# A change to a kernel

A Trainium2 kernel in Tile. Each change is traced through the code before it is run; then its result is given, and at the end why.

## The inputs

From the reference program:

~~~python
D_MODEL = 2048
BATCH = 1
SEQ = 256
DEPTH = 1
GRID_W = 64
WIN_H = 8
WIN_W = 16
Q_BLOCK = 128
HEAD_DIM = 128
NA_WIDTH = D_MODEL // 2
NA_HEADS = NA_WIDTH // HEAD_DIM
SSM_WIDTH = D_MODEL // 4
SSM_CH = 16
SSM_GROUPS = SSM_WIDTH // SSM_CH
SSM_STATE = 64
MEM_WIDTH = D_MODEL // 4
MEM_HEADS = 4
MEM_HEAD_DIM = MEM_WIDTH // MEM_HEADS
N_MEM = 256
MIX_WIDTH = NA_WIDTH + SSM_WIDTH + MEM_WIDTH
IN_WIDTH = 3 * NA_WIDTH + SSM_WIDTH + MEM_WIDTH
D_FF = 4 * D_MODEL
EPS = 1e-6
DT_MIN = 1e-3
DT_MAX = 1e-1
LAM_RE_MAX = -1e-4
kernel_name = "hybrid_natten_s5_memory_block"
_first_inputs = setup_inputs
_narrow_inputs = setup_inputs
~~~

The reference program's inputs, by name, type and shape:

~~~text
x: float32 [1, 256, 2048]
mem: float32 [1, 256, 2048]
norm_mix_pre: float32 [1, 2048]
w_in: float32 [1, 2048, 4096]
na_rpb: float32 [1, 8, 15, 31]
ssm_lam_re: float32 [1, 2, 32, 64]
ssm_lam_im: float32 [1, 2, 32, 64]
ssm_log_dt: float32 [1, 2, 32]
ssm_b_re: float32 [1, 2, 32, 64, 16]
ssm_b_im: float32 [1, 2, 32, 64, 16]
ssm_c_re: float32 [1, 2, 32, 16, 64]
ssm_c_im: float32 [1, 2, 32, 16, 64]
ssm_d: float32 [1, 32, 16]
w_glu: float32 [1, 512, 512]
b_glu: float32 [1, 512]
mem_norm: float32 [1, 2048]
w_mem_kv: float32 [1, 2048, 1024]
out_norm_na: float32 [1, 1024]
out_norm_ssm: float32 [1, 512]
out_norm_mem: float32 [1, 512]
w_out: float32 [1, 2048, 2048]
norm_mix_post: float32 [1, 2048]
norm_mlp_pre: float32 [1, 2048]
w_ff1: float32 [1, 2048, 8192]
w_ff2: float32 [1, 8192, 2048]
norm_mlp_post: float32 [1, 2048]
~~~

## The kernel

This version passes the check below. Parts that the changes do not touch are left out, as marked.

~~~python
import math
from contextlib import ExitStack
import numpy as np
import concourse.bass as bass
import concourse.tile as tile
from concourse import mybir
from concourse._compat import with_exitstack
from concourse.masks import make_identity
F32 = mybir.dt.float32
F32R = mybir.dt.float32r
I32 = mybir.dt.int32
AF = mybir.ActivationFunctionType
ALU = mybir.AluOpType
AX = mybir.AxisListType
PSUM = bass.MemoryType.PSUM
S = 256
D = 2048
KT = D // 128
DFF = 4 * D
GRID_W = 64
WIN_H = 8
WIN_W = 16
NAH = 8
MEMH = 4
EPS = 1e-6
LAM_RE_MAX = -1e-4
SCALE = 128 ** -0.5
MASKED = -3.0e38
CH = 8
G1 = 14
HALF = DFF // 2 // 128
GLU_AT = 4
V_PRE, V_MEM, V_NA, V_SSM, V_MO, V_POST, V_MLP, V_BGLU, V_D, NV = 0, 16, 32, 40, 44, 48, 64, 80, 84, 88
def plan():
    p = []
    def k_outer(m, cols, rows=KT):
        for k in range(rows):
            p.extend((m, k, c) for c in cols)
    def out_outer(m, cols, ks):
        for c in cols:
            p.extend((m, k, c) for k in ks)
# ... lines 42 to 68 left out
def stream(mats):
    p = plan()
    out = np.empty((len(p) // CH, 128, CH, 128), np.float32)
    flat = {n: w.reshape(w.shape[0] // 128, 128, w.shape[1] // 128, 128) for n, w in mats.items()}
    for i, (m, k, c) in enumerate(p):
        out[i // CH, :, i % CH, :] = flat[m][k, :, c, :]
    return out.reshape(len(p) // CH, 128, CH * 128)
@with_exitstack
def hybrid_kernel(ctx: ExitStack, tc: tile.TileContext, A: dict, out: bass.AP, dbg=None):
    nc = tc.nc
    ctx.enter_context(tc.manual_schedule())
    mult, add, sub = ALU.mult, ALU.add, ALU.subtract
    V, G, ACT, PE = nc.vector, nc.gpsimd, nc.scalar, nc.tensor
    const = ctx.enter_context(tc.tile_pool(name="const", bufs=1))
    wpool = ctx.enter_context(tc.tile_pool(name="wpool", bufs=3))
    small = ctx.enter_context(tc.tile_pool(name="small", bufs=4))
    ps = ctx.enter_context(tc.tile_pool(name="ps", bufs=1, space=PSUM))
    def acc():
        return ps.tile([128, 512], F32, name="acc", tag="acc", bufs=4)
    def att():
        return ps.tile([128, 512], F32, name="att", tag="att", bufs=2)
    def big():
        return ps.tile([128, 1024], F32, name="big", tag="big", bufs=1)
    def tt(eng, o, a, b, op):
        eng.tensor_tensor(o, a, b, op=op)
    def stt(o, a, s, b, op0, op1):
        V.scalar_tensor_tensor(o, a, s, b, op0=op0, op1=op1)
    def ts(o, a, s1, op0, s2=None, op1=None, eng=None):
        if op1 is None:
            (eng or V).tensor_scalar(o, a, s1, None, op0=op0)
        else:
            (eng or V).tensor_scalar(o, a, s1, s2, op0=op0, op1=op1)
    def act(o, i, f=AF.Copy, **kw):
        ACT.activation(o, i, f, **kw)
    def split(h, l, src, g):
        act(h, src, AF.Copy, scale=g)
        stt(l, src, g, h.bitcast(F32), mult, sub)
    vecs = const.tile([128, NV], F32, name="vecs")
    ACT.dma_start(vecs, A["vecs"])
    lam = const.tile([128, 3, 32], F32, name="lam")
    ACT.dma_start(lam, A["lam"])
    ident = const.tile([128, 128], F32, name="ident")
    make_identity(nc, ident)
    ones = const.tile([128, 2], F32, name="ones")
    G.memset(ones, 1.0)
    def col(base, i=0):
        return vecs[:, base + i:base + i + 1]
    tasks = []
    room = [0.0, 0.0]
    TICK, CAP = 2600.0, 5000.0
    def dv(n, k=1):
        return k * (100 + 1.04 * n)
    def pl(n, k=1):
        return k * (130 + 2.25 * n)
    def spawn(gen, pri=1):
        i = sum(1 for t in tasks if t[0] <= pri)
        tasks.insert(i, (pri, gen))
        return gen
    def live(gen):
        return any(t[1] is gen for t in tasks)
    def step(gen):
        try:
            c = next(gen) or ()
            d, p, e = (tuple(c) + (0, 0, 0))[:3]
            room[0] += e - d
            room[1] += e - p
        except StopIteration:
            tasks[:] = [t for t in tasks if t[1] is not gen]
    def tick(d, p):
        room[0] = min(room[0] + TICK - d, CAP)
        room[1] = min(room[1] + TICK - p, CAP)
        for _, g in list(tasks):
            if room[0] <= 0 or room[1] <= 0:
                break
            step(g)
    def drain(g):
        while live(g):
            for _, t in list(tasks):
                step(t)
    def wait_for(g):
        while live(g):
            yield ()
    wsrc = A["w"]
    NCHUNK = wsrc.shape[0]
    AHEAD, PREF = 2, 3
    before_dma, before_conv = {}, {}
    pool_share = [False]
    on_pool = {}
# ... lines 157 to 159 left out
        cur, pos = -1, CH
        nd = nv = 0
    def w_dma(upto):
        while W.nd <= min(upto, NCHUNK - 1):
            c = W.nd
            for f in before_dma.pop(c, ()):
                f()
            W.raw[c] = wpool.tile([128, CH * 128], F32, name="wraw", tag="wraw", bufs=3)
            nc.sync.dma_start(W.raw[c], wsrc[c])
            W.nd += 1
    def w_conv(upto):
        while W.nv <= min(upto, NCHUNK - 1):
            c = W.nv
            w_dma(c)
            for f in before_conv.pop(c, ()):
                f()
            h = wpool.tile([128, CH * 128], F32R, name="wh", tag="wh", bufs=3)
            l = wpool.tile([128, CH * 128], F32R, name="wl", tag="wl", bufs=3)
            r = W.raw.pop(c)
            n = CH * 128
            cuts = [0, 256, n] if c == 0 else [0, n]
            on_pool[c] = pool_share[0] and room[1] > 2300.0 and room[0] < 3000.0
            for a, b in zip(cuts, cuts[1:]):
                act(h[:, a:b], r[:, a:b])
                tt(G if on_pool[c] else V, l[:, a:b], r[:, a:b], h[:, a:b].bitcast(F32), sub)
            W.con[c] = (h, l)
            W.nv += 1
            w_dma(c + PREF)
    def take(n):
        if W.pos == CH:
            if W.cur >= 0:
                del W.con[W.cur]
            W.cur += 1
            W.pos = 0
            w_conv(W.cur + AHEAD)
            if W.cur > 0:
                tick(0.0 if on_pool.get(W.cur + AHEAD) else 1200.0, 2400.0 if on_pool.get(W.cur + AHEAD) else 0.0)
        h, l = W.con[W.cur]
        a, b = W.pos * 128, (W.pos + n) * 128
        W.pos += n
        return h[:, a:b], l[:, a:b]
    def mm3(o, wh, wl, xh, xl, start, stop):
        PE.matmul(o, wh, xh, start=start, stop=False, skip_group_check=True)
        PE.matmul(o, wh, xl, start=False, stop=False, skip_group_check=True)
        PE.matmul(o, wl, xh, start=False, stop=stop, skip_group_check=True)
    def mm_tok(o, fh, fl, wh, wl, start, stop):
        PE.matmul(o, fh, wh, start=start, stop=False, skip_group_check=True)
        PE.matmul(o, fh, wl, start=False, stop=False, skip_group_check=True)
        PE.matmul(o, fl, wh, start=False, stop=stop, skip_group_check=True)
    def rms(srcs, inv, name, bank=att, bcast=True):
        p = bank()
        for t in range(2):
            for i, s in enumerate(srcs):
                PE.matmul(p[:, t:t + 1], s[:, t * 128:(t + 1) * 128], ones[:, 0:1], start=(i == 0),
                          stop=(i == len(srcs) - 1), skip_group_check=True)
        v = small.tile([128, 2], F32, name="rv", tag="rv")
        ts(v, p[:, 0:2], inv, mult, EPS, add)
        r = const.tile([128, 2], F32, name="rs_" + name)
        rsqrt(r, v)
        yield 2200, 0, 400
        if not bcast:
            return r, None
        yield ()
        b = const.tile([128, 256], F32, name="rb_" + name, tag="rb", bufs=3)
        for t in range(2):
            PE.matmul(p[:, 256 + t * 128:256 + (t + 1) * 128], r[:, t:t + 1].to_broadcast([128, 128]), ident,
                      start=True, stop=True, skip_group_check=True)
        act(b, p[:, 256:512])
        yield 0, 0, 400
        return r, b
    def run(g):
        while True:
            try:
                next(g)
            except StopIteration as e:
                return e.value
    def rsqrt(r, v):
        h = small.tile([128, 2], I32, name="rh", tag="rh")
        y = small.tile([128, 2], F32, name="ry", tag="ry")
        t = small.tile([128, 2], F32, name="rt", tag="rt")
        ts(h, v.bitcast(I32), 1, ALU.logical_shift_right)
        ts(y.bitcast(I32), h, -1.0, mult, 1597463007.0, add)
        for i in range(4):
            tt(V, t, y, y, mult)
            tt(V, t, t, v, mult)
            ts(t, t, -0.5, mult, 1.5, add)
            tt(V, r if i == 3 else y, y, t, mult)
    A1 = ExitStack()
    A2 = ExitStack()
    a1 = A1.enter_context(tc.tile_pool(name="a1", bufs=1, side="left"))
    a2 = A2.enter_context(tc.tile_pool(name="a2", bufs=1, side="right"))
    xH = a1.tile([128, KT, 256], F32R, name="xH", tag="x16", bufs=2)
    xL = a1.tile([128, KT, 256], F32R, name="xL", tag="x16", bufs=2)
    xst, mst = {}, {}
    sums = {}
    def stage_in(store, src, k0, k1):
        q = k0 // 4
        if q not in store:
            store[q] = a1.tile([128, 4, 256], F32, name="xst", tag="xst", bufs=2)
        nc.sync.dma_start(store[q][:, k0 - 4 * q:k1 - 4 * q, :], src[:, k0:k1, :])
    def sumsq(name, src, eng=None, **kw):
        if name not in sums:
            sums[name] = a1.tile([128, 256], F32, name="sum_" + name, tag="sums", bufs=2)
            act(sums[name], src, AF.Square, **kw)
            return
        q = a1.tile([128, 256], F32, name="sq", tag="sq", bufs=2)
        act(q, src, AF.Square, **kw)
        tt(G, sums[name], sums[name], q, add)
    def x_prep(k):
        src = xst[k // 4][:, k % 4, :]
        split(xH[:, k, :], xL[:, k, :], src, col(V_PRE, k))
        sumsq("x", src)
    memS = {}
    def m_prep(k):
        src = mst[k // 4][:, k % 4, :]
        m = a1.tile([128, 2, 256], F32R, name="memS", tag="asb", bufs=4)
        memS[k] = m
        split(m[:, 0, :], m[:, 1, :], src, col(V_MEM, k))
        sumsq("m", src)
    for k0, k1 in ((0, 1), (1, 2), (2, 4), (4, 8), (8, 12), (12, 16)):
        before_dma.setdefault(k0, []).append(lambda k0=k0, k1=k1: stage_in(xst, A["xT"], k0, k1))
    for k0 in range(0, 16, 4):
# ... lines 282 to 286 left out
    def t32(name):
        return const.tile([128, 32], F32, name=name)
    lr, th, r2, lbr, lbi, cfr, cfi = (t32(n) for n in ("lr", "th", "r2", "lbr", "lbi", "cfr", "cfi"))
    pw = const.tile([128, 7, 2, 32], F32, name="pw")
    def s32(name):
        return small.tile([128, 32], F32, name=name, tag=name, bufs=1)
    def exp32(o, x):
        t, n, r, p = s32("et"), s32("en"), s32("er"), s32("ep")
        ni = small.tile([128, 32], I32, name="eni", tag="eni", bufs=1)
# ... lines 296 to 306 left out
    def lam_task():
        LR, LI, LD = lam[:, 0, :], lam[:, 1, :], lam[:, 2, :]
# ... lines 309 to 388 left out
    def idx(ut, d):
        return slice(ut * 8 + d * 4, ut * 8 + d * 4 + 4)
    bpad, cpad = {}, {}
    def load_b(ut):
        bpad[ut] = a2.tile([128, 2, 2, 4, 32], F32, name="bpad", tag="bpad", bufs=1)
        nc.sync.dma_start(bpad[ut], A["b"][:, ut])
    def load_c(ut):
        cpad[ut] = a2.tile([128, 2, 2, 4, 32], F32, name="cpad", tag="cpad", bufs=1)
        nc.sync.dma_start(cpad[ut], A["c"][:, ut])
    W1, W1T, CC, TAB, HH = {}, {}, {}, {}, {}
    TABOK, units = set(), []
    def bc4(x, d, ut):
        return x[:, idx(ut, d)][:, :, None].to_broadcast([128, 4, 32])
    def prep_b(ut):
        load_b(ut)
        w = W1[ut] = a2.tile([128, 2, 2, 4, 64], F32, name="W1", tag="W1", bufs=1)
        b = bpad[ut]
        for d in range(2):
            ob = w[:, d, :, :, 32:64] if d == 0 else w[:, d, :, :, 0:32]
            ol = w[:, d, :, :, 0:32] if d == 0 else w[:, d, :, :, 32:64]
            t = a2.tile([128, 2, 4, 32], F32, name="pt", tag="pt", bufs=1)
            for (o, s, r_, i_) in ((ob, b[:, d], cfr, cfi), (ol, ob, lbr, lbi)):
                tt(V, t, s, bc4(i_, d, ut)[:, None].to_broadcast([128, 2, 4, 32]), mult)
                tt(V, o, s, bc4(r_, d, ut)[:, None].to_broadcast([128, 2, 4, 32]), mult)
                tt(V, o[:, 0], o[:, 0], t[:, 1], sub)
                tt(V, o[:, 1], o[:, 1], t[:, 0], add)
                yield 2 * dv(256) + 2 * dv(128),
        yield ()
        wt = W1T[ut] = a2.tile([128, 2, 2, 2, 128], F32, name="W1T", tag="W1T", bufs=2)
        for d in range(2):
            p = att()
            for c in range(2):
                for h in range(2):
                    PE.transpose(p[:, (2 * c + h) * 128:(2 * c + h + 1) * 128],
                                 w[:, d, c, 2 * h:2 * h + 2, :].rearrange("p a b -> p (a b)"), ident)
            act(wt[:, d].rearrange("p a b c -> p (a b c)"), p)
            yield 0, 0, 440
    def prep_c(ut):
        load_c(ut)
        c = cpad[ut]
        cc = CC[ut] = a2.tile([128, 2, 2, 2, 4, 32], F32, name="CC", tag="CC", bufs=1)
        for d in range(2):
            C, L = cc[:, d, 0], cc[:, d, 1]
            G.tensor_copy(C[:, 0], c[:, d, 0])
            ts(C[:, 1], c[:, d, 1], -1.0, mult, 0.0, add, eng=G)
            t = a2.tile([128, 2, 4, 32], F32, name="pt2", tag="pt2", bufs=1)
            tt(G, t, C, bc4(lbi, d, ut)[:, None].to_broadcast([128, 2, 4, 32]), mult)
            tt(G, L, C, bc4(lbr, d, ut)[:, None].to_broadcast([128, 2, 4, 32]), mult)
            tt(G, L[:, 0], L[:, 0], t[:, 1], add)
            tt(G, L[:, 1], L[:, 1], t[:, 0], sub)
            yield 0, 1000 + 2 * pl(256) + 2 * pl(128)
    BD = const.tile([128, 2, 128], F32, name="BD")
    G.memset(BD, 0.0)
    def k0(ut):
        p = att()
        w, cc = W1[ut], CC[ut]
        for d in range(2):
            for q in range(4):
                b = (32, 64) if d == 0 else (0, 32)
                for c in range(2):
                    PE.matmul(p[32 * q:32 * q + 32, d * 32:d * 32 + 32], w[:, d, c, q, b[0]:b[1]],
                              cc[:, d, 0, c, q, :], start=(c == 0), stop=(c == 1), skip_group_check=True,
                              tile_position=(0, 32 * q))
        for q in range(4):
            r = slice(32 * q, 32 * q + 32)
            act(BD[r, :, r], p[r, 0:64].rearrange("p (a b) -> p a b", a=2))
        stt(BD, ident[:, None, :].to_broadcast([128, 2, 128]), col(V_D, ut), BD, mult, add)
    def table(ut, d):
        T = TAB[ut, d] = a2.tile([128, 2, 4, 128], F32, name="tab", tag="tab", bufs=2)
        t = a2.tile([128, 2, 4, 64], F32, name="tabt", tag="tabt", bufs=1)
        G.memset(T[:, 0, :, 0:1], 1.0)
        G.memset(T[:, 1, :, 0:1], 0.0)
        for l in range(7):
            k = 1 << l
            def p(c):
                return pw[:, l, c, idx(ut, d)][:, None, :, None].to_broadcast([128, 2, 4, k])
            E, O = T[:, :, :, 0:k], T[:, :, :, k:2 * k]
            tt(G, t[:, :, :, 0:k], E, p(1), mult)
            tt(G, O, E, p(0), mult)
            tt(G, O[:, 0], O[:, 0], t[:, 1, :, 0:k], sub)
            tt(G, O[:, 1], O[:, 1], t[:, 0, :, 0:k], add)
            if l in (3, 4, 5):
                yield 0, {3: 2800, 4: 1200, 5: 2200}[l]
        yield 0, 4100
        TABOK.add((ut, d))
    uT = a2.tile([128, 4, 256], F32, name="uT")
    U2 = a2.tile([128, 8, 128], F32, name="U2")
    def unit(ut, d):
        X = big()
        X5 = X.rearrange("p (h c s m) -> p h c s m", h=2, c=2, s=2)
        for c in range(2):
            for q in range(4):
                h = 64 * (q % 2)
                PE.matmul(X5[:, q % 2, c, q // 2, :], W1T[ut][h:h + 64, d, c, q // 2, :], U2[h:h + 64, 2 * ut + q // 2, :],
                          start=True, stop=True, skip_group_check=True)
        T = TAB[ut, d]
        AB = a2.tile([128, 2, 2, 512], F32, name="AB", tag="AB", bufs=2)
        a, b = AB[:, 0], AB[:, 1]
        a4 = a.rearrange("p c (q m) -> p c q m", q=4)
        b4 = b.rearrange("p c (q m) -> p c q m", q=4)
        for c in range(2):
            Xc = X5[:, :, c].rearrange("p h s m -> p s h m")
            tt(V, a4[:, c].rearrange("p (s h) m -> p s h m", s=2), Xc,
               T[:, 0].rearrange("p (s h) m -> p s h m", s=2), mult)
            tt(V, b4[:, c].rearrange("p (s h) m -> p s h m", s=2), Xc,
               T[:, 1].rearrange("p (s h) m -> p s h m", s=2), mult)
        yield dv(512, 4), 0, 1750
        tt(V, a[:, 0], a[:, 0], b[:, 1], add if d == 0 else sub)
        tt(V, a[:, 1], a[:, 1], b[:, 0], sub if d == 0 else add)
        yield dv(512, 2),
        for q in range(4):
            i = ut * 8 + d * 4 + q
            for c in range(2):
                z = a[:, c, q * 128:(q + 1) * 128]
                if d:
                    z = z[:, ::-1]
                V.tensor_tensor_scan(z, r2[:, i:i + 1].to_broadcast([128, 128]), z, 0.0, op0=mult, op1=add)
            if q == 1:
                yield dv(130, 4),
        yield dv(130, 4),
        Hd = HH[ut, d] = a2.tile([128, 2, 4, 128], F32, name="H", tag="H", bufs=2)
        tt(V, Hd, a4, T[:, 0][:, None].to_broadcast([128, 2, 4, 128]), mult)
        tt(G, b4, a4, T[:, 1][:, None].to_broadcast([128, 2, 4, 128]), mult)
        units.append(1)
        yield dv(1024), pl(1024)
        tt(G, Hd[:, 0], Hd[:, 0], b4[:, 1], sub if d == 0 else add)
        tt(G, Hd[:, 1], Hd[:, 1], b4[:, 0], add if d == 0 else sub)
        yield 0, pl(512, 2)
    yg = a2.tile([128, 4, 256], F32, name="yg")
    yHL = {}
    def ssm_out(ut):
        p = att()
        for i in range(2):
            PE.matmul(p[:, i * 128:(i + 1) * 128], BD[:, i, :], uT[:, ut, i * 128:(i + 1) * 128], start=(i == 0),
                      stop=False, skip_group_check=True)
        for i in range(2):
            for d in range(2):
                lam_c = (d == 0) == (i == 0)
                for c in range(2):
                    for q in range(4):
                        o0, h0, n = (0, 0, 128) if not lam_c else (1, 0, 127) if d == 0 else (0, 1, 127)
                        PE.matmul(p[32 * q:32 * q + 32, i * 128 + o0:i * 128 + o0 + n],
                                  CC[ut][:, d, 1 if lam_c else 0, c, q, :], HH[ut, d][:, c, q, h0:h0 + n],
                                  start=False, stop=(d == 1 and c == 1), skip_group_check=True,
                                  tile_position=(0, 32 * q))
        y = a2.tile([128, 256], F32, name="gy", tag="gy", bufs=1)
        t = a2.tile([128, 256], F32, name="gt", tag="gt", bufs=1)
        act(y, p[:, 0:256])
        act(t, p[:, 0:256], AF.Square)
        yield 0, 0, 2500
        ts(t, t, 0.044715, mult, 1.0, add, eng=G)
        tt(G, t, t, y, mult)
        act(t, t, AF.Tanh, scale=math.sqrt(2.0 / math.pi))
        yield 0, pl(256, 2)
        stt(yg[:, ut, :], t, 1.0, y, add, mult)
        if dbg:
            dbg(f"y{ut}", y)
        yield dv(256),
    ssm_done = []
    def tab_task():
        for n in range(8):
            while n - len(units) >= 2:
                yield ()
            yield from table(n // 2, n % 2)
    def ssm_task():
        yield from prep_b(0)
        while not ssm_done:
            yield ()
        for ut in range(4):
            yield from prep_c(ut)
            for d in range(2):
                while (ut, d) not in TABOK:
                    yield ()
                yield from unit(ut, d)
                if d == 0:
                    k0(ut)
                    yield 500, 0, 600
            nx = prep_b(ut + 1) if ut < 3 else iter(((), ()))
            for c in (next(nx), next(nx)):
                yield c
            yield from ssm_out(ut)
            yield from nx
        yield from ssm_fin()
    def ssm_fin():
        yHL["H"] = a2.tile([128, 4, 256], F32R, name="yH", tag="AB", bufs=2)
        yHL["L"] = a2.tile([128, 4, 256], F32R, name="yL", tag="AB", bufs=2)
        half = const.tile([128, 1], F32, name="half")
        V.memset(half, 0.5)
        for ut in range(4):
            split(yHL["H"][:, ut, :], yHL["L"][:, ut, :], yg[:, ut, :], half)
            yield dv(256),
    def att_task(qk, vt, bias, hl, name, gcol):
        q, k = qk[:, 0, :], qk[:, 1, :]
        yield ()
        p = att()
        for t in range(2):
            PE.matmul(p[:, t * 256:(t + 1) * 256], q[:, t * 128:(t + 1) * 128], k, start=True, stop=True,
                      skip_group_check=True)
        P = a1.tile([128, 2, 256], F32, name="P", tag="asb", bufs=4)
        Pf = P.rearrange("p a b -> p (a b)")
        if bias is None:
            ts(Pf, p, -SCALE, mult)
        else:
            stt(Pf, p, -SCALE, bias.rearrange("p a b -> p (a b)"), mult, sub)
        mn = small.tile([128, 2], F32, name="mn", tag="mn")
        sm = small.tile([128, 2], F32, name="sm", tag="sm")
        V.tensor_reduce(mn, P, axis=AX.X, op=ALU.min)
        for t in range(2):
            act(P[:, t, :], P[:, t, :], AF.Exp, bias=mn[:, t:t + 1], scale=-1.0, accum_out=sm[:, t:t + 1])
        V.reciprocal(sm, sm)
        for t in range(2):
            ts(P[:, t, :], P[:, t, :], sm[:, t:t + 1], mult)
        yield 2 * dv(512) + 700, 0, 860
        yield ()
        p = att()
        for kt in range(2):
            for t in range(2):
                PE.transpose(p[:, kt * 256 + t * 128:kt * 256 + (t + 1) * 128], P[:, t, kt * 128:(kt + 1) * 128],
                             ident)
        PT = a1.tile([128, 2, 256], F32, name="PT", tag="asb", bufs=4)
        act(PT.rearrange("p a b -> p (a b)"), p)
        yield 0, 0, 440
        p = att()
        for kt in range(2):
            PE.matmul(p[:, 0:256], vt[:, kt, :], PT[:, kt, :], start=(kt == 0), stop=(kt == 1),
                      skip_group_check=True)
        if gcol is None:
            act(hl, p[:, 0:256])
        else:
            split(hl[0], hl[1], p[:, 0:256], gcol)
        sumsq(name, p[:, 0:256])
        yield dv(256) if gcol is not None else 0, pl(256), 860
    def first():
        yield from lam_task()
        spawn(tab_task(), 8)
        yield from ssm_task()
    st = spawn(first(), 9)
    st_rx = {}
    def rx_task():
        yield ()
        st_rx["t"], st_rx["b"] = yield from rms([sums["x"]], 1.0 / D, "x", acc)
    pu = big()
    pq = [att(), att()]
    def g0out(o):
        return pu[:, o * 256:(o + 1) * 256] if o < 4 else pq[(o - 4) // 2][:, (o % 2) * 256:(o % 2) * 256 + 256]
    for k in range(KT):
        if k == 14:
            rx = spawn(rx_task(), pri=1)
        for o in range(8):
            wh, wl = take(1)
            mm3(g0out(o), wh, wl, xH[:, k, :], xL[:, k, :], start=(k == 0 and o % 2 == 0), stop=(k == KT - 1))
    qkm = a1.tile([128, MEMH, 2, 256], F32, name="qkm")
    drain(rx)
    def g0_evac():
        b = st_rx["b"]
        tt(V, uT, pu.rearrange("p (a b) -> p a b", a=4), b[:, None, :].to_broadcast([128, 4, 256]), mult)
        for j in range(2):
            tt(V, qkm[:, 2 * j:2 * j + 2, 0, :], pq[j].rearrange("p (a b) -> p a b", a=2),
               b[:, None, :].to_broadcast([128, 2, 256]), mult)
        yield dv(1024) + dv(512, 2),
        for q in range(4):
            for i in range(2):
# ... lines 651 to 663 left out
    def rm_task():
        yield ()
        st_rx["mt"], st_rx["mb"] = yield from rms([sums["m"]], 1.0 / D, "m")
    pk = [acc(), acc()]
    pv = [acc(), acc()]
    def mem_k(k):
        for o in range(4):
            wh, wl = take(1)
            m = memS[k]
            mm3(pk[o // 2][:, (o % 2) * 256:(o % 2) * 256 + 256], wh, wl, m[:, 0, :], m[:, 1, :],
                start=(k == 0 and o % 2 == 0), stop=(k == KT - 1))
    def mem_v(k):
        wh, wl = take(4)
        m = memS[k]
        for t in range(2):
            s = slice(t * 128, (t + 1) * 128)
            mm_tok(pv[t], m[:, 0, s], m[:, 1, s], wh, wl, start=(k == 0), stop=(k == KT - 1))
# ... lines 681 to 692 left out
    mixm = a1.tile([128, 2, MEMH, 256], F32R, name="mixm")
    yna = a1.tile([128, NAH, 256], F32, name="yna")
    rsX, rbX = st_rx["t"], st_rx["b"]
    memt = []
    vm = a1.tile([128, 2, 512], F32, name="v", tag="v", bufs=2)
# ... lines 698 to 702 left out
    def mem_task():
        for h in range(MEMH):
            yield from att_task(qkm[:, h], vm[:, :, h * 128:(h + 1) * 128], None, (mixm[:, 0, h, :], mixm[:, 1, h, :]),
                                "mo", col(V_MO, h))
        r, b = yield from rms([sums["mo"]], 1.0 / 512, "mo")
        st_rx["mo"] = b
# ... lines 709 to 711 left out
    def load_bias(h):
        biasT[h] = a1.tile([128, 2, 256], F32, name="bias", tag="xst", bufs=2)
        nc.sync.dma_start(biasT[h], A["bias"][h])
    for g in range(2):
# ... lines 716 to 721 left out
        vt = a1.tile([128, 2, 512], F32, name="v", tag="v", bufs=2)
        for t in range(2):
            act(vt[:, t, :], pv2[t], AF.Copy, scale=rsX[:, t:t + 1])
        for h in range(4 * g, 4 * g + 4):
# ... lines 726 to 732 left out
            qk = a1.tile([128, 2, 256], F32, name="qk", tag="qk", bufs=2)
# ... lines 734 to 738 left out
    acc1 = a1.tile([128, 16, 256], F32, name="acc1", tag="x16", bufs=2)
    mixn = a1.tile([128, 2, NAH, 256], F32R, name="mixn", tag="x16", bufs=2)
    def na_fin():
        for h in range(NAH):
            yield from wait_for(naT[h])
            split(mixn[:, 0, h, :], mixn[:, 1, h, :], yna[:, h, :], col(V_NA, h))
            yield dv(256),
        r, b = yield from rms([sums["na"]], 1.0 / 1024, "na")
        st_rx["na"] = b
    nf = spawn(na_fin(), pri=1)
    def pair2(ap, o):
        return ap[:, o:o + 2, :].rearrange("p a b -> p (a b)")
    for o in range(0, 16, 2):
        pp = acc()
# ... lines 753 to 761 left out
    def glu():
# ... lines 763 to 769 left out
        def fin():
            hb = const.tile([128, 4], F32, name="hb")
            ts(hb, vecs[:, V_BGLU:V_BGLU + 4], 0.5, mult)
            g4 = const.tile([128, 4], F32, name="g4")
            ts(g4, vecs[:, V_SSM:V_SSM + 4], 0.25, mult)
            for o in range(4):
                t = a2.tile([128, 256], F32, name="gt", tag="gt", bufs=1)
# ... lines 777 to 783 left out
            mixs["H"] = a2.tile([128, 4, 256], F32R, name="mixsH", tag="AB", bufs=2)
            mixs["L"] = a2.tile([128, 4, 256], F32R, name="mixsL", tag="AB", bufs=2)
            for o in range(4):
                tt(V, yg[:, o, :], yg[:, o, :], b, mult)
                split(mixs["H"][:, o, :], mixs["L"][:, o, :], yg[:, o, :], g4[:, o:o + 1])
                yield dv(256, 2),
            if dbg:
                dbg("ys", yg.rearrange("p a b -> p (a b)"))
        return spawn(fin(), pri=1)
    gl = None
    for o in range(0, 16, 2):
        if o == 2 * GLU_AT:
            drain(st)
            gl = glu()
        pp = acc()
        for j in range(2):
            for k in range(8):
                wh, wl = take(1)
                mm3(pp[:, j * 256:(j + 1) * 256], wh, wl, mixn[:, 0, k, :], mixn[:, 1, k, :], start=(k == 0),
                    stop=(k == 7))
        t = a1.tile([128, 2, 256], F32, name="wt", tag="asb", bufs=4)
        tt(V, t, pp.rearrange("p (a b) -> p a b", a=2), st_rx["na"][:, None, :].to_broadcast([128, 2, 256]), mult)
        tt(G, acc1[:, o:o + 2, :], acc1[:, o:o + 2, :], t, add)
    drain(gl)
    pool_share[0] = False
    last = []
    s2 = a1.tile([128, 2, 256], F32, name="s2")
    for o in range(0, 16, 2):
        pp = acc()
        for j in range(2):
            for k in range(4):
                wh, wl = take(1)
                mm3(pp[:, j * 256:(j + 1) * 256], wh, wl, mixs["H"][:, k, :], mixs["L"][:, k, :], start=(k == 0),
                    stop=(k == 3))
        a = acc1[:, o:o + 2, :]
        tt(V, a, pp.rearrange("p (a b) -> p a b", a=2), a, add)
        if o == 0:
            act(s2, a, AF.Square)
        else:
            q = a1.tile([128, 2, 256], F32, name="sq2", tag="asb", bufs=4)
            act(q, a, AF.Square)
            if o < 14:
                tt(G, s2, s2, q, add)
            else:
                last.append(q)
        for j in range(2):
            if o < 14:
                act(acc1[:, o + j, :], acc1[:, o + j, :], AF.Copy, scale=col(V_POST, o + j))
    A2.close()
    B = ExitStack()
    bp = B.enter_context(tc.tile_pool(name="bp", bufs=1, side="right"))
    x1 = bp.tile([128, KT, 256], F32, name="x1")
    for k in range(0, KT, 4):
        nc.sync.dma_start(x1[:, k:k + 4, :], A["xT"][:, k:k + 4, :])
    hH = bp.tile([128, KT, 256], F32R, name="hH")
    hL = bp.tile([128, KT, 256], F32R, name="hL")
    q = last[0]
    r1, b1 = run(rms([s2[:, 0, :], s2[:, 1, :], q[:, 0, :], q[:, 1, :]], 1.0 / D, "r1"))
    for j in (14, 15):
        act(acc1[:, j, :], acc1[:, j, :], AF.Copy, scale=col(V_POST, j))
    if dbg:
        dbg("m1", acc1.rearrange("p a b -> p (a b)"))
    def h_prep(k):
        t = acc1[:, k, :]
        tt(V, t, t, b1, mult)
        tt(V, x1[:, k, :], x1[:, k, :], t, add)
        split(hH[:, k, :], hL[:, k, :], x1[:, k, :], col(V_MLP, k))
    for k in range(3):
        h_prep(k)
    pg = [acc() for _ in range(4)] + [att(), att()] + [big()]
    def g1out(o):
        return (pg[o // 2] if o < 12 else pg[6])[:, (o % 2) * 256:(o % 2) * 256 + 256]
    for k in range(KT):
        if 0 < k < KT - 2:
            h_prep(k + 2)
        for o in range(G1):
            wh, wl = take(1)
            mm3(g1out(o), wh, wl, hH[:, k, :], hL[:, k, :], start=(k == 0 and o % 2 == 0), stop=(k == KT - 1))
    A1.close()
    C = ExitStack()
    cp = C.enter_context(tc.tile_pool(name="cp", bufs=1, side="left"))
    fH = cp.tile([128, HALF, 256], F32R, name="fH", tag="fH")
    fL = cp.tile([128, HALF, 256], F32R, name="fL", tag="fL")
    x1t = cp.tile([128, 2, D], F32, name="x1t")
    facc = cp.tile([128, 2, D], F32, name="facc")
    g3t = {}
    def load_g3(o):
        g3t[o] = cp.tile([128, 512], F32, name="g3", tag="g3", bufs=2)
        nc.sync.dma_start(g3t[o], A["g3"][:, o * 512:(o + 1) * 512].to_broadcast([128, 512]))
    fs = small.tile([128, 2, 4], F32, name="fs", bufs=1)
    def f_evac(src, o):
        r = cp.tile([128, 512], F32, name="fr", tag="fr", bufs=2)
        f = cp.tile([128, 512], F32, name="ff", tag="ff", bufs=2)
        act(r, src, AF.Relu)
        tt(V, f, r, r, mult)
        act(pair2(fH, o), r, AF.Square)
        tt(V, pair2(fL, o), f, pair2(fH, o).bitcast(F32), sub)
    def g1_evac():
        for o in range(0, G1, 2):
            src = pg[o // 2][:, 0:512]
            f_evac(src, o)
            yield dv(512, 2),
    s3 = cp.tile([128, 256], F32, name="s3")
    def x1_task():
        for k in range(KT):
            if k == 0:
                act(s3, x1[:, 0, :], AF.Square)
            else:
                q = cp.tile([128, 256], F32, name="sq3", tag="sq3", bufs=1)
# ... lines 893 to 902 left out
        rt, _ = yield from rms([s3], 1.0 / D, "r2", bcast=False)
        st_rx["r2"] = rt
    ge = spawn(g1_evac(), 2)
    for half in range(2):
# ... lines 907 to 920 left out
        for o in range(4):
            po = [acc(), acc()]
            for k in range(HALF):
                wh, wl = take(4)
                for t in range(2):
                    s = slice(t * 128, (t + 1) * 128)
                    mm_tok(po[t], fH[:, k, s], fL[:, k, s], wh, wl, start=(k == 0), stop=(k == HALF - 1))
            c = slice(o * 512, (o + 1) * 512)
            if half == 1:
                load_g3(o)
            for t in range(2):
                if half == 0:
                    act(facc[:, t, c], po[t])
                else:
                    tt(V, facc[:, t, c], po[t], facc[:, t, c], add)
                    q = cp.tile([128, 512], F32, name="ff", tag="ff", bufs=2)
                    act(q, facc[:, t, c], AF.Square, accum_out=fs[:, t, o:o + 1])
                    if o < 3:
                        tt(G, facc[:, t, c], facc[:, t, c], g3t[o][:, :], mult)
        if half == 0:
            fH = cp.tile([128, HALF, 256], F32R, name="fH", tag="fH")
            fL = cp.tile([128, HALF, 256], F32R, name="fL", tag="fL")
    rt = st_rx["r2"]
    r22, r24, v, r = (small.tile([128, 2], F32, name=n, bufs=1) for n in ("r22", "r24", "fv", "fr2"))
    tt(V, r22, rt, rt, mult)
    tt(V, r24, r22, r22, mult)
    V.tensor_reduce(v, fs, axis=AX.X, op=add)
    tt(V, v, v, r24, mult)
    ts(v, v, 1.0 / D, mult, EPS, add)
    rsqrt(r, v)
    tt(V, r, r, r22, mult)
    o, c = 3, slice(3 * 512, 4 * 512)
    for t in range(2):
        tt(V, facc[:, t, c], facc[:, t, c], g3t[o][:, :], mult)
    for t in range(2):
        for o in range(4):
            c = slice(o * 512, (o + 1) * 512)
            stt(facc[:, t, c], facc[:, t, c], r[:, t:t + 1], x1t[:, t, c], mult, add)
            if o % 2:
                c2 = slice((o - 1) * 512, (o + 1) * 512)
                nc.sync.dma_start(out[t, :, c2], facc[:, t, c2])
    C.close()
    B.close()
PERM = np.concatenate([np.arange(0, S, 2), np.arange(1, S, 2)])
def arrange(inputs):
    I = {k: np.asarray(v) for k, v in inputs.items()}
    f = lambda n: I[n][0]
    def fmajor(a):
        return np.ascontiguousarray(a.T.reshape(KT, 128, a.shape[0]).transpose(1, 0, 2))
    def cols(v):
        return v.reshape(-1, 128).T
    A = {}
    A["w"] = stream({n: f(n) for n in ("w_in", "w_mem_kv", "w_glu", "w_out", "w_ff1", "w_ff2")})
    A["xT"] = fmajor(I["x"][0][PERM])
    A["memT"] = fmajor(I["mem"][0])
    A["vecs"] = np.ascontiguousarray(np.concatenate(
        [cols(f(n)) for n in ("norm_mix_pre", "mem_norm", "out_norm_na", "out_norm_ssm", "out_norm_mem",
                              "norm_mix_post", "norm_mlp_pre", "b_glu")] + [cols(f("ssm_d").reshape(-1))], axis=1))
    A["g3"] = np.ascontiguousarray(f("norm_mlp_post").reshape(1, D))
    def per_state(v):
        return v.reshape(2, 4, 4, 2, 64).transpose(3, 4, 1, 0, 2).reshape(128, 32)
    ldt = np.broadcast_to(f("ssm_log_dt")[:, :, None], (2, 32, 64))
    A["lam"] = np.ascontiguousarray(np.stack([per_state(f("ssm_lam_re")), per_state(f("ssm_lam_im")), per_state(ldt)],
                                             axis=1))
    def blocks(re, im):
        z = np.zeros((2, 64, 4, 2, 2, 4, 2, 16), np.float32)
        for c, a in enumerate((re, im)):
            a = a.reshape(2, 4, 4, 2, 64, 16).transpose(3, 4, 1, 0, 2, 5)
            for j in range(2):
                z[j, :, :, :, c, :, j, :] = a[j]
        return z.reshape(128, 4, 2, 2, 4, 32)
# ... lines 992 to 1006 left out
def kernel(**inputs):
# ... lines 1008 to 1011 left out
    A = {k[3:-5]: nc.dram_tensor(k, v.shape, mybir.dt.from_np(v.dtype), kind="ExternalInput").ap()
         for k, v in arrays.items()}
    out = nc.dram_tensor("out_0_dram", (2, 128, D), F32, kind="ExternalOutput").ap()
# ... lines 1015 to 1020 left out
~~~

## The check

Each version is built for the chip and then run in the instruction-level simulator with its race detector on. The run must end, and the outputs must be finite and agree with the reference within bounds. A version can fail by a data race, a semaphore race, a deadlock, NaN or inf, wrong values, a read of memory that it has not written, or a refusal by the build. The simulator fills memory that was never written with NaN and refuses most reads of bytes that still belong to an earlier tile. Tile gives a tile its slot at its first write; tiles of one tag take their slots in the order in which the code first writes them, while other ready work may be reordered; a deadlock over slots is found when the kernel is built.

## Change 1, to the kernel above

~~~diff
--- before.py
+++ after.py
@@ -103,14 +103,24 @@
     def split(h, l, src, g):
         act(h, src, AF.Copy, scale=g)
         stt(l, src, g, h.bitcast(F32), mult, sub)
+    BD = const.tile([128, 2, 128], F32, name="BD")
+    V.memset(BD, 0.0)
+    dummy = small.tile([128, 2], F32, name="dummy", bufs=1)
+    act(dummy, BD[:, 0, 0:2], AF.Exp)
     vecs = const.tile([128, NV], F32, name="vecs")
-    ACT.dma_start(vecs, A["vecs"])
+    nc.sync.dma_start(vecs, A["vecs"])
     lam = const.tile([128, 3, 32], F32, name="lam")
     ACT.dma_start(lam, A["lam"])
+    def keep_warm(p, n):
+        for _ in range(n):
+            PE.matmul(p[:, 0:128], BD[:, 0, :], BD[:, 1, :], start=True, stop=True, skip_group_check=True)
+    keep_warm(acc(), 18)
     ident = const.tile([128, 128], F32, name="ident")
     make_identity(nc, ident)
     ones = const.tile([128, 2], F32, name="ones")
     G.memset(ones, 1.0)
+    mhalf = const.tile([128, 2], F32, name="mhalf")
+    G.memset(mhalf, -0.5)
     def col(base, i=0):
         return vecs[:, base + i:base + i + 1]
     tasks = []
@@ -193,7 +203,7 @@
             W.pos = 0
             w_conv(W.cur + AHEAD)
             if W.cur > 0:
-                tick(0.0 if on_pool.get(W.cur + AHEAD) else 1200.0, 2400.0 if on_pool.get(W.cur + AHEAD) else 0.0)
+                tick(0.0 if on_pool.get(W.cur + AHEAD) else 1800.0 if W.cur < 32 else 1200.0, 2400.0 if on_pool.get(W.cur + AHEAD) else 0.0)
         h, l = W.con[W.cur]
         a, b = W.pos * 128, (W.pos + n) * 128
         W.pos += n
@@ -206,7 +216,7 @@
         PE.matmul(o, fh, wh, start=start, stop=False, skip_group_check=True)
         PE.matmul(o, fh, wl, start=False, stop=False, skip_group_check=True)
         PE.matmul(o, fl, wh, start=False, stop=stop, skip_group_check=True)
-    def rms(srcs, inv, name, bank=att, bcast=True):
+    def rms(srcs, inv, name, bank=att, bcast=True, root=None, copy=True):
         p = bank()
         for t in range(2):
             for i, s in enumerate(srcs):
@@ -215,15 +225,20 @@
         v = small.tile([128, 2], F32, name="rv", tag="rv")
         ts(v, p[:, 0:2], inv, mult, EPS, add)
         r = const.tile([128, 2], F32, name="rs_" + name)
-        rsqrt(r, v)
-        yield 2200, 0, 400
+        (root or rsqrt)(r, v)
+        yield 2700, 0, 400
         if not bcast:
             return r, None
-        yield ()
-        b = const.tile([128, 256], F32, name="rb_" + name, tag="rb", bufs=3)
+        if copy:
+            yield ()
+            yield ()
+        p = bank()
         for t in range(2):
             PE.matmul(p[:, 256 + t * 128:256 + (t + 1) * 128], r[:, t:t + 1].to_broadcast([128, 128]), ident,
                       start=True, stop=True, skip_group_check=True)
+        if not copy:
+            return r, p[:, 256:512]
+        b = const.tile([128, 256], F32, name="rb_" + name, tag="rb", bufs=3)
         act(b, p[:, 256:512])
         yield 0, 0, 400
         return r, b
@@ -239,11 +254,18 @@
         t = small.tile([128, 2], F32, name="rt", tag="rt")
         ts(h, v.bitcast(I32), 1, ALU.logical_shift_right)
         ts(y.bitcast(I32), h, -1.0, mult, 1597463007.0, add)
-        for i in range(4):
+        ts(v, v, 0.5, mult)
+        for i in range(3):
             tt(V, t, y, y, mult)
-            tt(V, t, t, v, mult)
-            ts(t, t, -0.5, mult, 1.5, add)
-            tt(V, r if i == 3 else y, y, t, mult)
+            stt(t, t, 1.0 if i < 2 else -1.0, v, mult, mult)
+            stt(r if i == 2 else y, t, -1.5 if i < 2 else 1.5, y, add, mult)
+    def rsqrt_pool(r, v):
+        y = small.tile([128, 2], F32, name="ry", tag="ry")
+        t = small.tile([128, 2], F32, name="rt", tag="rt")
+        tt(G, y, v, mhalf, ALU.pow)
+        tt(V, t, y, y, mult)
+        stt(t, t, -0.5, v, mult, mult)
+        stt(r, t, 1.5, y, add, mult)
     A1 = ExitStack()
     A2 = ExitStack()
     a1 = A1.enter_context(tc.tile_pool(name="a1", bufs=1, side="left"))
@@ -437,8 +459,6 @@
             tt(G, L[:, 0], L[:, 0], t[:, 1], add)
             tt(G, L[:, 1], L[:, 1], t[:, 0], sub)
             yield 0, 1000 + 2 * pl(256) + 2 * pl(128)
-    BD = const.tile([128, 2, 128], F32, name="BD")
-    G.memset(BD, 0.0)
     def k0(ut):
         p = att()
         w, cc = W1[ut], CC[ut]
@@ -492,10 +512,10 @@
                T[:, 0].rearrange("p (s h) m -> p s h m", s=2), mult)
             tt(V, b4[:, c].rearrange("p (s h) m -> p s h m", s=2), Xc,
                T[:, 1].rearrange("p (s h) m -> p s h m", s=2), mult)
+        big_free.append(1)
         yield dv(512, 4), 0, 1750
         tt(V, a[:, 0], a[:, 0], b[:, 1], add if d == 0 else sub)
         tt(V, a[:, 1], a[:, 1], b[:, 0], sub if d == 0 else add)
-        yield dv(512, 2),
         for q in range(4):
             i = ut * 8 + d * 4 + q
             for c in range(2):
@@ -503,17 +523,16 @@
                 if d:
                     z = z[:, ::-1]
                 V.tensor_tensor_scan(z, r2[:, i:i + 1].to_broadcast([128, 128]), z, 0.0, op0=mult, op1=add)
-            if q == 1:
-                yield dv(130, 4),
-        yield dv(130, 4),
+            if q == 0:
+                yield dv(512, 2) + dv(130, 2),
+        yield dv(130, 6),
         Hd = HH[ut, d] = a2.tile([128, 2, 4, 128], F32, name="H", tag="H", bufs=2)
         tt(V, Hd, a4, T[:, 0][:, None].to_broadcast([128, 2, 4, 128]), mult)
         tt(G, b4, a4, T[:, 1][:, None].to_broadcast([128, 2, 4, 128]), mult)
         units.append(1)
-        yield dv(1024), pl(1024)
         tt(G, Hd[:, 0], Hd[:, 0], b4[:, 1], sub if d == 0 else add)
         tt(G, Hd[:, 1], Hd[:, 1], b4[:, 0], add if d == 0 else sub)
-        yield 0, pl(512, 2)
+        yield dv(1024), pl(1024) + pl(512, 2)
     yg = a2.tile([128, 4, 256], F32, name="yg")
     yHL = {}
     def ssm_out(ut):
@@ -535,6 +554,7 @@
         t = a2.tile([128, 256], F32, name="gt", tag="gt", bufs=1)
         act(y, p[:, 0:256])
         act(t, p[:, 0:256], AF.Square)
+        h_free.update((2 * ut, 2 * ut + 1))
         yield 0, 0, 2500
         ts(t, t, 0.044715, mult, 1.0, add, eng=G)
         tt(G, t, t, y, mult)
@@ -550,24 +570,34 @@
             while n - len(units) >= 2:
                 yield ()
             yield from table(n // 2, n % 2)
+    prepb, prepc, k0s, unit_end, big_free = set(), set(), set(), set(), []
+    def until(f):
+        while not f():
+            yield ()
+    def prep_task():
+        for ut in range(4):
+            yield from until(lambda: ut == 0 or ut - 1 in k0s)
+            yield from prep_b(ut)
+            prepb.add(ut)
+    def unit_task(par):
+        for n in range(par, 8, 2):
+            ut, d = n // 2, n % 2
+            yield from until(lambda: ssm_done and ut in prepb and (ut, d) in TABOK and len(big_free) == n
+                             and n - len(units) < 2 and (n < 2 or n - 2 in h_free))
+            yield from unit(ut, d)
+            unit_end.add(n)
+    h_free = set()
     def ssm_task():
-        yield from prep_b(0)
-        while not ssm_done:
-            yield ()
         for ut in range(4):
             yield from prep_c(ut)
-            for d in range(2):
-                while (ut, d) not in TABOK:
-                    yield ()
-                yield from unit(ut, d)
-                if d == 0:
-                    k0(ut)
-                    yield 500, 0, 600
-            nx = prep_b(ut + 1) if ut < 3 else iter(((), ()))
-            for c in (next(nx), next(nx)):
-                yield c
+            yield from until(lambda: ut in prepb)
+            k0(ut)
+            k0s.add(ut)
+            yield 500, 0, 600
+            yield from until(lambda: 2 * ut + 1 in unit_end)
+            yield ()
+            yield ()
             yield from ssm_out(ut)
-            yield from nx
         yield from ssm_fin()
     def ssm_fin():
         yHL["H"] = a2.tile([128, 4, 256], F32R, name="yH", tag="AB", bufs=2)
@@ -608,6 +638,7 @@
         PT = a1.tile([128, 2, 256], F32, name="PT", tag="asb", bufs=4)
         act(PT.rearrange("p a b -> p (a b)"), p)
         yield 0, 0, 440
+        yield ()
         p = att()
         for kt in range(2):
             PE.matmul(p[:, 0:256], vt[:, kt, :], PT[:, kt, :], start=(kt == 0), stop=(kt == 1),
@@ -620,9 +651,12 @@
         yield dv(256) if gcol is not None else 0, pl(256), 860
     def first():
         yield from lam_task()
-        spawn(tab_task(), 8)
-        yield from ssm_task()
-    st = spawn(first(), 9)
+        spawn(tab_task(), 7)
+        spawn(prep_task(), 6)
+        spawn(unit_task(0), 4)
+        spawn(unit_task(1), 4)
+    spawn(first(), 2)
+    st = spawn(ssm_task(), 5)
     st_rx = {}
     def rx_task():
         yield ()
@@ -806,8 +840,23 @@
         tt(G, acc1[:, o:o + 2, :], acc1[:, o:o + 2, :], t, add)
     drain(gl)
     pool_share[0] = False
-    last = []
+    last = {}
     s2 = a1.tile([128, 2, 256], F32, name="s2")
+    def post2(o):
+        yield ()
+        a = acc1[:, o:o + 2, :]
+        if o == 0:
+            act(s2, a, AF.Square)
+        else:
+            q = a1.tile([128, 2, 256], F32, name="sq2", tag="asb", bufs=4)
+            act(q, a, AF.Square)
+            if o < 12:
+                tt(G, s2, s2, q, add)
+            else:
+                last[o] = q
+        for j in range(2):
+            ts(acc1[:, o + j, :], acc1[:, o + j, :], col(V_POST, o + j), mult, 0.0, add, eng=G)
+        yield 0, pl(512, 2)
     for o in range(0, 16, 2):
         pp = acc()
         for j in range(2):
@@ -815,20 +864,13 @@
                 wh, wl = take(1)
                 mm3(pp[:, j * 256:(j + 1) * 256], wh, wl, mixs["H"][:, k, :], mixs["L"][:, k, :], start=(k == 0),
                     stop=(k == 3))
-        a = acc1[:, o:o + 2, :]
-        tt(V, a, pp.rearrange("p (a b) -> p a b", a=2), a, add)
-        if o == 0:
-            act(s2, a, AF.Square)
-        else:
-            q = a1.tile([128, 2, 256], F32, name="sq2", tag="asb", bufs=4)
-            act(q, a, AF.Square)
-            if o < 14:
-                tt(G, s2, s2, q, add)
-            else:
-                last.append(q)
-        for j in range(2):
-            if o < 14:
-                act(acc1[:, o + j, :], acc1[:, o + j, :], AF.Copy, scale=col(V_POST, o + j))
+            if o == 14:
+                tt(V, acc1[:, o + j, :], pp[:, j * 256:(j + 1) * 256], acc1[:, o + j, :], add)
+        if o < 14:
+            a = acc1[:, o:o + 2, :]
+            tt(V, a, pp.rearrange("p (a b) -> p a b", a=2), a, add)
+            pt = spawn(post2(o), 1)
+    drain(pt)
     A2.close()
     B = ExitStack()
     bp = B.enter_context(tc.tile_pool(name="bp", bufs=1, side="right"))
@@ -837,8 +879,12 @@
         nc.sync.dma_start(x1[:, k:k + 4, :], A["xT"][:, k:k + 4, :])
     hH = bp.tile([128, KT, 256], F32R, name="hH")
     hL = bp.tile([128, KT, 256], F32R, name="hL")
-    q = last[0]
-    r1, b1 = run(rms([s2[:, 0, :], s2[:, 1, :], q[:, 0, :], q[:, 1, :]], 1.0 / D, "r1"))
+    q = a1.tile([128, 2, 256], F32, name="sq2", tag="asb", bufs=4)
+    for j in range(2):
+        act(q[:, j, :], acc1[:, 14 + j, :], AF.Square)
+    q12 = last[12]
+    r1, b1 = run(rms([s2[:, 0, :], s2[:, 1, :], q12[:, 0, :], q12[:, 1, :], q[:, 0, :], q[:, 1, :]], 1.0 / D, "r1",
+                     root=rsqrt_pool, copy=False))
     for j in (14, 15):
         act(acc1[:, j, :], acc1[:, j, :], AF.Copy, scale=col(V_POST, j))
     if dbg:
@@ -850,9 +896,11 @@
         split(hH[:, k, :], hL[:, k, :], x1[:, k, :], col(V_MLP, k))
     for k in range(3):
         h_prep(k)
-    pg = [acc() for _ in range(4)] + [att(), att()] + [big()]
+    pg = [acc() for _ in range(4)] + [att()]
+    pb = big()
+    pg += [pb[:, 0:512], pb[:, 512:1024]]
     def g1out(o):
-        return (pg[o // 2] if o < 12 else pg[6])[:, (o % 2) * 256:(o % 2) * 256 + 256]
+        return pg[o // 2][:, (o % 2) * 256:(o % 2) * 256 + 256]
     for k in range(KT):
         if 0 < k < KT - 2:
             h_prep(k + 2)
@@ -944,21 +992,27 @@
     r22, r24, v, r = (small.tile([128, 2], F32, name=n, bufs=1) for n in ("r22", "r24", "fv", "fr2"))
     tt(V, r22, rt, rt, mult)
     tt(V, r24, r22, r22, mult)
+    lastf = [cp.tile([128, 512], F32, name="fr", tag="fr", bufs=2) for _ in range(2)]
     V.tensor_reduce(v, fs, axis=AX.X, op=add)
     tt(V, v, v, r24, mult)
     ts(v, v, 1.0 / D, mult, EPS, add)
-    rsqrt(r, v)
+    rsqrt_pool(r, v)
     tt(V, r, r, r22, mult)
     o, c = 3, slice(3 * 512, 4 * 512)
     for t in range(2):
-        tt(V, facc[:, t, c], facc[:, t, c], g3t[o][:, :], mult)
-    for t in range(2):
-        for o in range(4):
+        tt(G, lastf[t], facc[:, t, c], g3t[3][:, :], mult)
+    for o in range(4):
+        for t in range(2):
             c = slice(o * 512, (o + 1) * 512)
-            stt(facc[:, t, c], facc[:, t, c], r[:, t:t + 1], x1t[:, t, c], mult, add)
-            if o % 2:
-                c2 = slice((o - 1) * 512, (o + 1) * 512)
-                nc.sync.dma_start(out[t, :, c2], facc[:, t, c2])
+            if o == 1:
+                act(facc[:, t, c], facc[:, t, c], AF.Copy, scale=r[:, t:t + 1])
+                tt(G, facc[:, t, c], facc[:, t, c], x1t[:, t, c], add)
+            else:
+                stt(facc[:, t, c], facc[:, t, c] if o < 3 else lastf[t], r[:, t:t + 1], x1t[:, t, c], mult, add)
+    for o in (0, 2, 1, 3):
+        for t in range(2):
+            c = slice(o * 512, (o + 1) * 512)
+            nc.sync.dma_start(out[t, :, c], facc[:, t, c])
     C.close()
     B.close()
 PERM = np.concatenate([np.arange(0, S, 2), np.arange(1, S, 2)])
~~~

### Trace

1. The diff, in order.
- `BD` moves to the top (V memset); `dummy` takes an Exp; `vecs` loads through sync; `keep_warm` puts 18 matmuls in one `acc` tile; `mhalf` holds -0.5.
- `tick` charges 1800 while `W.cur < 32`.
- `rms` takes a second `bank()`, with `root` and `copy`. `rsqrt` has three signed steps; `rsqrt_pool` is new.
- `unit`, `prep_task`, `unit_task` and `ssm_task` are split (tags `AB`, `H`, `tab`, `W1`, `W1T`, `CC`, `big`).
- `att_task` has one more yield; priorities change.
- `post2` replaces inline squares; `r1` keeps its broadcast in PSUM; `pg` is one `att` plus two halves of `big`.
- The tail uses `lastf` in tag `fr`, and output goes out in quarters.

2. Warm-up. `V.memset(BD, 0.0)` precedes both `act(dummy, BD[:, 0, 0:2], AF.Exp)` and the matmuls. `dummy` and the `acc` result have no readers. All 18 matmuls have `start=True`, write 128 fp32 columns of one bank on one engine, and use one of four slots. `k0` later writes only diagonal blocks, so the zeros it needs remain. Nothing is unwritten here.

3. `rsqrt`: is the sign right? `v` becomes v/2. Trip 0: t = y²v/2, y ← (t-1.5)y, negative. Trip 1: t is positive again, y ← (t-1.5)y, positive. Trip 2: t = -y²v/2, r = (t+1.5)y, positive. A seed error near 3.4% goes to about 2e-3, 5e-6, then fp32 rounding. `rsqrt_pool` takes v^-0.5 from SBUF operands on G, then one ordinary step: -0.5·y²·v+1.5. The operands are all [128, 2] fp32 in SBUF, which GpSimd can reach; `mhalf` is memset at the top. The Trainium skill does not say how the pool evaluates `pow`.

4. PSUM in `r1`. The first `att` tile is read by `ts(v, p[:, 0:2], ...)`; the second holds `b1` until `h_prep(15)`, emitted at k = 13. `pg` then takes a third `att` tile, which needs only the first tile's slot. `acc` 4 + `att` 2 + `big` 2 = 8 banks. `pg` has 4+1+2 = 7 entries for o//2 in 0..6; `pb[:, 0:512]` and `pb[:, 512:1024]` are whole banks, and each o%2 == 0 start clears only its own bank. `g1_evac` slices `[:, 0:512]` of either form. In `h_prep`, `tt(V, t, t, b1, mult)` has one PSUM input, which the Trainium skill's PSUM page permits on VectorE.

5. Two-unit pipeline, slots by hand.
- `big`: unit n needs `len(big_free) == n`, appended after the V reads of unit n-1. Its one slot is free in issue order.
- `AB`: unit n follows n-2 in the same task, so two slots suffice.
- `H`: n ≥ 2 needs `n - 2 in h_free`, set after the `ssm_out` matmuls.
- `tab`: table n waits for n-1 counted units. `units.append(1)` follows both reads of T; the later G operations use only `Hd` and `b4`.
- `W1`: `prep_b(ut)` waits for `k0(ut-1)`. `W1T` slot ut-2 was last read by units that `ssm_out(ut-2)` already waited for.
- `CC` and `BD`: `prep_c(ut)` and `k0(ut)` follow `ssm_out(ut-1)` in one generator.

First trip: units 0 and 1 run, `ssm_out(0)` adds {0, 1}. Middle: units 2 and 3 start after it. Last: 7 ends, `ssm_fin` takes `AB`.

6. Does `2 * ut + 1 in unit_end` imply that the even unit is emitted? Both tasks have priority 4; `spawn` inserts after equals, so `unit_task(0)` is stepped first in every pass. Unit 7 starts only after unit 6 appended to `big_free`. The even unit stays ahead; `HH[ut, 0]` exists when `ssm_out` reads it.

7. `ssm_task` is spawned beside `first()`, no longer behind `lam_task`. `prep_c(0)` reads `lbr` and `lbi`: can this come before they are written? `first` has priority 2 and is stepped first. Each early tick gives 2600 - 1800 = 800 V room, and `tick` breaks when room is spent, so a costly `lam_task` step keeps priority 5 from running. There are 15 ticks in the first GEMM (16 chunks). `drain(rx)` however steps every task regardless of room, a few times. Whether `lbr` and `lbi` are already emitted by then depends on `lam_task`, whose body and yields are left out. This stays open, as the main risk.

8. Could `prep_b(0)` request `att` while `pq` holds both slots? It is spawned only after `lam_task`, and its transposes come five yields later. The early V budget fell from 1400 to 800 per tick, so it arrives later than before; `drain(rx)` adds only a few passes. The change moves away from that cycle, though the exact count also rests on the left-out body.

9. `post2`. It yields first, then squares, adds into `s2` for o in 2..10, stores `last[12]`, and scales on G after the square in dependency order. `drain(pt)` waits for o = 12; equal-priority older entries are stepped before it, so all are done. The sum s2 + last[12] + q(14, 15) covers all 16 rows, unscaled. Rows 14 and 15 are scaled later by ACT. `asb` has four slots and two held squares at most beside short-lived tiles.

10. At o = 14, V reads `pp[:, 0:256]` while j = 1 is to write the same bank. Tile orders same-bank accesses of two engines, so the second group waits; its `start` clears bits, not the finished data.

11. Tail. `lastf` is written by G from `facc` column block 3, left unmultiplied by `o < 3`, times `g3t[3]`. Block 1 is scaled by ACT, then `x1t` is added on G: the same formula as `stt`. The four 512-column blocks for each t cover 2048 columns. Each `fr` slot is freed by its last `f_evac` read.

12. Weighing. The slot waits close in issue order, arithmetic agrees and banks are disjoint. The riskiest new access is `prep_c(0)` on `lbr`/`lbi`; the priority order with `if room[0] <= 0 or room[1] <= 0: break` holds it back during the ticks, and only the unseen split of `lam_task` leaves doubt at `drain(rx)`. If it fails, an unwritten read comes first, with the slot cycle of step 8 second. The forecast is a pass.

Verdict before the run: it passes the check (chance of passing: 69 in 100).

### Result

The version passed the check.

## Why change 1 passed

A near version deadlocked:

~~~text
DeadlockException: Deadlock detected!
Tile att_5322 (needed by I-5366, InstMatmult from kernel.py::212) is waiting for a slot of tag 'att' (without tag= or offset=, a tile's tag is its name) of pool 'ps' (bufs=2); all of that tag's slots are held by att_5300, att_5321.
Tile wh_5388 (needed by I-5390, InstActivation from kernel.py::102) is waiting for a slot of tag 'wh' (without tag= or offset=, a tile's tag is its name) of pool 'wpool' (bufs=3); all of that tag's slots are held by wh_5223, wh_5324, wh_5354.
[cut]
~~~

From that version to this one:

~~~diff
--- before.py
+++ after.py
@@ -897,7 +897,9 @@
     for k in range(3):
         h_prep(k)
-    pg = [acc() for _ in range(4)] + [att(), att()] + [big()]
+    pg = [acc() for _ in range(4)] + [att()]
+    pb = big()
+    pg += [pb[:, 0:512], pb[:, 512:1024]]
     def g1out(o):
-        return (pg[o // 2] if o < 12 else pg[6])[:, (o % 2) * 256:(o % 2) * 256 + 256]
+        return pg[o // 2][:, (o % 2) * 256:(o % 2) * 256 + 256]
     for k in range(KT):
         if 0 < k < KT - 2:
~~~

The easiest place to break was the PSUM slot of `b1`. With `copy=False`, `rms` returns `p[:, 256:512]` of its second `bank()`, an `att` tile, and that tag has `bufs=2`. Every `h_prep` reads it, the last being `h_prep(15)`, emitted at k = 13.

The near version kept `[att(), att()]` in `pg`. The first takes the slot of the sums tile, read for the last time by `ts(v, p[:, 0:2], ...)`. The second, first written at k = 0 for o = 10, needs `b1`'s slot. The message says `att_5322` waits while `att_5300` and `att_5321` hold both slots; likely these are `pg[5]`, `b1` and `pg[4]`. PE then stops, the weight tiles it would read stay held, and `wh_5388` waits too. The later `h_prep` reads of `b1` stand in V's order behind the subtraction that waits for that conversion (likely), so `b1` is never released.

Here `pg` takes one `att`, and o = 10 to 13 go to `pb[:, 0:512]` and `pb[:, 512:1024]`, two whole banks that `big()` already owned. The rule, that a tile needs a slot at its first write, is the check's; the slot counts come from the code. The starting kernel was protected by `act(b, p[:, 256:512])`, which copied the broadcast into SBUF.

On a chip. No chip run of this version is shown, and a pass in the simulator leaves that open.

The trace in hindsight. Step 4 decided it: "a third `att` tile, which needs only the first tile's slot". The final ranking passed over this spot and named `lbr`/`lbi` instead.

Step 2 is false in "`k0` later writes only diagonal blocks": its last line, `stt(BD, ident[:, None, :]..., BD, mult, add)`, writes all of `BD`. The zeros survive because `ident` is zero off the diagonal.

Step 8's "arrives later than before" is a guess: the tick's V room fell from 1400 to 800, but `first` also moved from priority 9 to 2, with `prep_task` at 6.

Steps 7 and 8 rested on the left-out `lam_task`. The pass settles both doubts for the simulated build: no unwritten read of `lbr` or `lbi`, no slot cycle over `pq`.

To carry over. When a change leaves a broadcast in a PSUM tile rather than copying it to SBUF, count that tag's slots until the broadcast's last reader, and check that no accumulator first written earlier needs the same slot.
